# Top-k threshold search re-encoded with a Vector/Scalar split, and the A-mixer query projection sharing its weights across both sequence halves

A Trainium2 kernel in Tile, reviewed for correctness before it was run.

## The reference

~~~python
import jax, jax.numpy as jnp
from jax import lax
import numpy as np
D_MODEL = 1024
BATCH = 1
SEQ = 1024
DEPTH = 2
N_MIXERS = 3
BLOCK = 128
ROPE_THETA = 500000.0
ROPE_FRAC = 4
EPS = 1e-6
NEG_INF = -1e30
A_HEADS = 8
A_QK_DIM = 128
A_ROPE_DIM = A_QK_DIM // ROPE_FRAC
A_NOPE_DIM = A_QK_DIM - A_ROPE_DIM
A_V_DIM = 128
A_KV_RANK = 256
IDX_HEADS = 16
IDX_DIM = 64
TOPK_MAX = 256
B_HEADS = 16
B_KV_HEADS = 4
B_HEAD_DIM = 64
B_WINDOW = 128
C_HEADS = 8
C_HEAD_DIM = 128
C_BRANCHES = ((128, 1), (512, 4), (2048, 16))
MEM_LEN = 256
MEM_HEADS = 4
MEM_HEAD_DIM = 64
MEM_WIDTH = MEM_HEADS * MEM_HEAD_DIM
D_FF = 2816
CONV_WIDTH = 3
MIX_WIDTH = 1024
OUT_IN = MIX_WIDTH + MEM_WIDTH
A_SPLITS = (A_HEADS * A_QK_DIM, A_KV_RANK, A_ROPE_DIM, IDX_HEADS * IDX_DIM, IDX_DIM, IDX_HEADS, MEM_WIDTH)
B_SPLITS = (B_HEADS * B_HEAD_DIM, B_KV_HEADS * B_HEAD_DIM, B_KV_HEADS * B_HEAD_DIM, MEM_WIDTH)
C_SPLITS = (C_HEADS * C_HEAD_DIM, C_HEADS * C_HEAD_DIM, C_HEADS * C_HEAD_DIM, MEM_WIDTH)
N_A = len(range(0, DEPTH, N_MIXERS))
N_B = len(range(1, DEPTH, N_MIXERS))
N_C = len(range(2, DEPTH, N_MIXERS))
kernel_name = 'hybrid_dsa_swa_dilated_memory_convffn'
def rmsnorm(x, g):
    xf = x.astype(jnp.float32)
    y = xf * lax.rsqrt(jnp.mean(xf * xf, axis=-1, keepdims=True) + EPS)
    return (y * g.astype(jnp.float32)).astype(x.dtype)
def split_cols(t, sizes):
    return jnp.split(t, np.cumsum(sizes)[:-1].tolist(), axis=-1)
def rope_tables(positions, rot_dim):
    inv = ROPE_THETA ** (-jnp.arange(0, rot_dim, 2, dtype=jnp.float32) / rot_dim)
    ang = positions.astype(jnp.float32)[..., None] * inv
    return jnp.cos(ang), jnp.sin(ang)
def apply_partial_rope(x, cos, sin):
    half = cos.shape[-1]
    rot = 2 * half
    xf = x[..., :rot].astype(jnp.float32)
    x1, x2 = xf[..., :half], xf[..., half:]
    c, s = cos[:, :, None, :], sin[:, :, None, :]
    xr = jnp.concatenate([x1 * c - x2 * s, x2 * c + x1 * s], axis=-1).astype(x.dtype)
    return jnp.concatenate([xr, x[..., rot:]], axis=-1)
def banded_window_attention(q, k, v, max_dist, scale, sink=None):
    B, n = q.shape[0], q.shape[1]
    nb = -(-n // BLOCK)
    pad = nb * BLOCK - n
    if pad:
        q = jnp.pad(q, ((0, 0), (0, pad), (0, 0), (0, 0), (0, 0)))
        k = jnp.pad(k, ((0, 0), (0, pad), (0, 0), (0, 0)))
        v = jnp.pad(v, ((0, 0), (0, pad), (0, 0), (0, 0)))
    qb = q.reshape(B, nb, BLOCK, *q.shape[2:])
    kb = k.reshape(B, nb, BLOCK, *k.shape[2:])
    vb = v.reshape(B, nb, BLOCK, *v.shape[2:])
    prev = ((0, 0), (1, 0), (0, 0), (0, 0), (0, 0))
    kk = jnp.concatenate([jnp.pad(kb[:, :-1], prev), kb], axis=2)
    vv = jnp.concatenate([jnp.pad(vb[:, :-1], prev), vb], axis=2)
    s = jnp.einsum('bnqhgd,bnkhd->bnhgqk', qb, kk).astype(jnp.float32) * scale
    qi = jnp.arange(BLOCK)[:, None]
    kj = jnp.arange(2 * BLOCK)[None, :]
    dist = BLOCK + qi - kj
    band = (dist >= 0) & (dist <= max_dist)
    blk = jnp.arange(nb)[:, None, None]
    mask = band[None] & ((blk > 0) | (kj >= BLOCK)[None])
    s = jnp.where(mask[None, :, None, None], s, NEG_INF)
    m = jnp.max(s, axis=-1)
    if sink is not None:
        sk = sink.astype(jnp.float32)[None, None, :, :, None]
        m = jnp.maximum(m, sk)
    p = jnp.exp(s - m[..., None])
    l = jnp.sum(p, axis=-1)
    if sink is not None:
        l = l + jnp.exp(sk - m)
    p = p / l[..., None]
    o = jnp.einsum('bnhgqk,bnkhd->bnqhgd', p, vv.astype(jnp.float32))
    o = o.reshape(B, nb * BLOCK, *o.shape[3:])[:, :n].astype(q.dtype)
    lse = (m + jnp.log(l)).transpose(0, 1, 4, 2, 3)
    lse = lse.reshape(B, nb * BLOCK, *lse.shape[3:])[:, :n]
    return o, lse
def dsa_attention(q_nope, q_rope, c_kv, k_rope, q_idx, k_idx, w_idx, w_uk, w_uv):
    B, S = q_nope.shape[0], q_nope.shape[1]
    topk = min(TOPK_MAX, S // 4)
    nb = S // BLOCK
    scale = A_QK_DIM ** -0.5
    q_lat = jnp.einsum('bshn,rhn->bshr', q_nope, w_uk)
    key_pos = jnp.arange(S)
    def to_blocks(t):
        return t.reshape(B, nb, BLOCK, *t.shape[2:]).swapaxes(0, 1)
    def one_block(args):
        ql, qr, qi, wi, t = args
        dots = jnp.einsum('bqhd,bsd->bqhs', qi, k_idx).astype(jnp.float32)
        score = jnp.einsum('bqhs,bqh->bqs', jax.nn.relu(dots), wi.astype(jnp.float32))
        causal = key_pos[None, :] <= t[:, None]
        score = jnp.where(causal[None], score, -jnp.inf)
        _, idx = lax.top_k(score, topk)
        c_sel = jax.vmap(lambda c, i: c[i])(c_kv, idx)
        kr_sel = jax.vmap(lambda c, i: c[i])(k_rope, idx)
        s = (jnp.einsum('bqhr,bqkr->bqhk', ql, c_sel)
             + jnp.einsum('bqhe,bqke->bqhk', qr, kr_sel)).astype(jnp.float32) * scale
        valid = idx <= t[None, :, None]
        s = jnp.where(valid[:, :, None, :], s, NEG_INF)
        p = jax.nn.softmax(s, axis=-1)
        return jnp.einsum('bqhk,bqkr->bqhr', p, c_sel.astype(jnp.float32)).astype(ql.dtype)
    t_ids = jnp.arange(S).reshape(nb, BLOCK)
    o_lat = lax.map(one_block, (to_blocks(q_lat), to_blocks(q_rope), to_blocks(q_idx), to_blocks(w_idx), t_ids))
    o_lat = o_lat.swapaxes(0, 1).reshape(B, S, A_HEADS, A_KV_RANK)
    return jnp.einsum('bshr,rhv->bshv', o_lat, w_uv)
def mixer_a(h, cos32, sin32, cos16, sin16, w_in, kv_norm, w_uk, w_uv):
    B, S, _ = h.shape
    q, c_kv, k_rope, q_idx, k_idx, w_idx, q_mem = split_cols(h @ w_in, A_SPLITS)
    q = apply_partial_rope(q.reshape(B, S, A_HEADS, A_QK_DIM), cos32, sin32)
    q_rope, q_nope = q[..., :A_ROPE_DIM], q[..., A_ROPE_DIM:]
    k_rope = apply_partial_rope(k_rope[:, :, None, :], cos32, sin32)[:, :, 0]
    c_kv = rmsnorm(c_kv, kv_norm)
    q_idx = apply_partial_rope(q_idx.reshape(B, S, IDX_HEADS, IDX_DIM), cos16, sin16)
    k_idx = apply_partial_rope(k_idx[:, :, None, :], cos16, sin16)[:, :, 0]
    w_idx = w_idx * (IDX_HEADS * IDX_DIM) ** -0.5
    o = dsa_attention(q_nope, q_rope, c_kv, k_rope, q_idx, k_idx, w_idx, w_uk, w_uv)
    return o.reshape(B, S, A_HEADS * A_V_DIM), q_mem
def mixer_b(h, cos16, sin16, w_in, sinks):
    B, S, _ = h.shape
    q, k, v, q_mem = split_cols(h @ w_in, B_SPLITS)
    group = B_HEADS // B_KV_HEADS
    q = apply_partial_rope(q.reshape(B, S, B_HEADS, B_HEAD_DIM), cos16, sin16)
    k = apply_partial_rope(k.reshape(B, S, B_KV_HEADS, B_HEAD_DIM), cos16, sin16)
    v = v.reshape(B, S, B_KV_HEADS, B_HEAD_DIM)
    q = q.reshape(B, S, B_KV_HEADS, group, B_HEAD_DIM)
    o, _ = banded_window_attention(q, k, v, B_WINDOW - 1, B_HEAD_DIM ** -0.5,
                                   sink=sinks.reshape(B_KV_HEADS, group))
    return o.reshape(B, S, B_HEADS * B_HEAD_DIM), q_mem
def dilate(t, d):
    B, S = t.shape[0], t.shape[1]
    return t.reshape(B, S // d, d, *t.shape[2:]).swapaxes(1, 2).reshape(B * d, S // d, *t.shape[2:])
def undilate(t, d, B):
    n = t.shape[1]
    return t.reshape(B, d, n, *t.shape[2:]).swapaxes(1, 2).reshape(B, n * d, *t.shape[2:])
def mixer_c(h, cos32, sin32, w_in):
    B, S, _ = h.shape
    q, k, v, q_mem = split_cols(h @ w_in, C_SPLITS)
    q = apply_partial_rope(q.reshape(B, S, C_HEADS, C_HEAD_DIM), cos32, sin32)
    k = apply_partial_rope(k.reshape(B, S, C_HEADS, C_HEAD_DIM), cos32, sin32)
    v = v.reshape(B, S, C_HEADS, C_HEAD_DIM)
    outs, lses = [], []
    for window, d in C_BRANCHES:
        o_g, lse_g = banded_window_attention(dilate(q, d)[:, :, :, None], dilate(k, d), dilate(v, d),
                                             window // d, C_HEAD_DIM ** -0.5)
        outs.append(undilate(o_g[:, :, :, 0], d, B))
        lses.append(undilate(lse_g[..., 0], d, B))
    alpha = jax.nn.softmax(jnp.stack(lses), axis=0)
    o = jnp.sum(alpha[..., None] * jnp.stack(outs).astype(jnp.float32), axis=0).astype(h.dtype)
    return o.reshape(B, S, C_HEADS * C_HEAD_DIM), q_mem
def memory_cross_attention(q_mem, mem_n, w_mem_kv):
    B, S, _ = q_mem.shape
    k, v = jnp.split(mem_n @ w_mem_kv, 2, axis=-1)
    k = k.reshape(B, -1, MEM_HEADS, MEM_HEAD_DIM)
    v = v.reshape(B, -1, MEM_HEADS, MEM_HEAD_DIM)
    q = q_mem.reshape(B, S, MEM_HEADS, MEM_HEAD_DIM)
    s = jnp.einsum('bshd,bmhd->bhsm', q, k).astype(jnp.float32) * MEM_HEAD_DIM ** -0.5
    p = jax.nn.softmax(s, axis=-1)
    o = jnp.einsum('bhsm,bmhd->bshd', p, v.astype(jnp.float32)).astype(q_mem.dtype)
    return o.reshape(B, S, MEM_WIDTH)
def conv_glu_ffn(h, w_up, conv_w, conv_b, w_down):
    S = h.shape[1]
    a, b = jnp.split(h @ w_up, 2, axis=-1)
    a_pad = jnp.pad(a, ((0, 0), (CONV_WIDTH - 1, 0), (0, 0)))
    a = sum(conv_w[j] * a_pad[:, j:j + S] for j in range(CONV_WIDTH)) + conv_b
    return (jax.nn.silu(a) * b) @ w_down
def setup_inputs(seed: int = 0) -> dict:
    key = jax.random.key(seed)
    ks = iter(jax.random.split(key, 40))
    def w(shape, fan_in):
        return jax.random.normal(next(ks), shape, jnp.float32) * fan_in ** -0.5
    def gain(shape):
        return 1.0 + 0.02 * jax.random.normal(next(ks), shape, jnp.float32)
    x = jax.random.normal(next(ks), (BATCH, SEQ, D_MODEL), jnp.float32)
    mem = jax.random.normal(next(ks), (BATCH, MEM_LEN, D_MODEL), jnp.float32)
    offset = jax.random.randint(next(ks), (BATCH, 1), 0, 4096, dtype=jnp.int32)
    positions = offset + jnp.arange(SEQ, dtype=jnp.int32)[None, :]
    return {
        'x': x, 'mem': mem, 'positions': positions,
        'g_mix': gain((DEPTH, D_MODEL)), 'g_ffn': gain((DEPTH, D_MODEL)),
        'g_mem': gain((D_MODEL,)), 'g_final': gain((D_MODEL,)),
        'w_mem_kv': w((DEPTH, D_MODEL, 2 * MEM_WIDTH), D_MODEL),
        'a_w_in': w((N_A, D_MODEL, sum(A_SPLITS)), D_MODEL),
        'a_kv_norm': gain((N_A, A_KV_RANK)),
        'a_w_uk': w((N_A, A_KV_RANK, A_HEADS, A_NOPE_DIM), A_KV_RANK),
        'a_w_uv': w((N_A, A_KV_RANK, A_HEADS, A_V_DIM), A_KV_RANK),
        'a_w_out': w((N_A, OUT_IN, D_MODEL), OUT_IN),
        'b_w_in': w((N_B, D_MODEL, sum(B_SPLITS)), D_MODEL),
        'b_sinks': 0.5 * jax.random.normal(next(ks), (N_B, B_HEADS), jnp.float32),
        'b_w_out': w((N_B, OUT_IN, D_MODEL), OUT_IN),
        'c_w_in': w((N_C, D_MODEL, sum(C_SPLITS)), D_MODEL),
        'c_w_out': w((N_C, OUT_IN, D_MODEL), OUT_IN),
        'f_w_up': w((DEPTH, D_MODEL, 2 * D_FF), D_MODEL),
        'f_conv_w': w((DEPTH, CONV_WIDTH, D_FF), CONV_WIDTH),
        'f_conv_b': 0.02 * jax.random.normal(next(ks), (DEPTH, D_FF), jnp.float32),
        'f_w_down': w((DEPTH, D_FF, D_MODEL), D_FF),
    }
def reference(x, mem, positions, g_mix, g_ffn, g_mem, g_final, w_mem_kv,
              a_w_in, a_kv_norm, a_w_uk, a_w_uv, a_w_out,
              b_w_in, b_sinks, b_w_out, c_w_in, c_w_out,
              f_w_up, f_conv_w, f_conv_b, f_w_down):
    cos32, sin32 = rope_tables(positions, A_QK_DIM // ROPE_FRAC)
    cos16, sin16 = rope_tables(positions, B_HEAD_DIM // ROPE_FRAC)
    mem_n = rmsnorm(mem, g_mem)
    for i in range(DEPTH):
        kind, j = i % N_MIXERS, i // N_MIXERS
        h = rmsnorm(x, g_mix[i])
        if kind == 0:
            mix, q_mem = mixer_a(h, cos32, sin32, cos16, sin16, a_w_in[j], a_kv_norm[j], a_w_uk[j], a_w_uv[j])
            w_out = a_w_out[j]
        elif kind == 1:
            mix, q_mem = mixer_b(h, cos16, sin16, b_w_in[j], b_sinks[j])
            w_out = b_w_out[j]
        else:
            mix, q_mem = mixer_c(h, cos32, sin32, c_w_in[j])
            w_out = c_w_out[j]
        mem_o = memory_cross_attention(q_mem, mem_n, w_mem_kv[i])
        x = x + jnp.concatenate([mix, mem_o], axis=-1) @ w_out
        x = x + conv_glu_ffn(rmsnorm(x, g_ffn[i]), f_w_up[i], f_conv_w[i], f_conv_b[i], f_w_down[i])
    return rmsnorm(x, g_final)
_drawn_inputs = setup_inputs
def setup_inputs(seed=0):
    import zlib
    import numpy as np
    out = dict(_drawn_inputs(seed))
    spreads = {}
    factors = {'g_mix': 3.67,
     'g_ffn': 2.711,
     'g_mem': 8.0,
     'g_final': 7.517,
     'a_kv_norm': 8.0,
     'b_sinks': 64.0,
     'f_conv_b': 3.889}
    for name, (base, spread) in spreads.items():
        noise = np.random.default_rng([zlib.crc32(name.encode()), seed]).standard_normal(out[name].shape)
        drawn = base * np.exp(spread * noise) if base else spread * noise
        out[name] = __import__('jax').numpy.asarray(drawn.astype(out[name].dtype))
    for name, factor in factors.items():
        out[name] = (out[name] * factor).astype(out[name].dtype)
    return out
~~~

## The kernel before

This version passed the check below.

Parts that the change does not touch are left out, as marked.

~~~python
from collections import deque
import numpy as np
import concourse.bass as bass
from concourse import mybir
from concourse.masks import make_identity
F32 = mybir.dt.float32
R32 = mybir.dt.float32r
I32 = mybir.dt.int32
BF16 = mybir.dt.bfloat16
AF = mybir.ActivationFunctionType
OP = mybir.AluOpType
AX = mybir.AxisListType
D, T, HT, MEM = 1024, 1024, 512, 256
DFF = 2816
NF = DFF // 128
EPS = 1e-6
NEG = -1e30
TOPK = 256
NB = 8
A_SCALE = 128.0 ** -0.5
MAGIC = 12582912.0
TWO_PI = 6.283185307179586
# ... lines 23 to 36 left out
class Weights:
    LOAD, SPLIT = 5, 2
    def __init__(self, t, order):
        self.t, self.order, self.seen = t, order, []
        self.pos = self.loaded = self.ready = 0
# ... lines 42 to 105 left out
    def pump(self):
        n = len(self.order)
        self.load(min(len(self.loads), (self.need[self.pos - 1] if self.pos else 0) + self.ahead))
        while self.ready < min(n, self.pos + self.SPLIT):
            self._split()
    def get(self, *entry):
        if self.order is None:
            self.seen.append(entry)
# ... lines 114 to 130 left out
class Trunk:
    def __init__(self, nc, pools, a, order):
        self.nc, self.a = nc, a
        self.sb, self.cst, self.ps, self.dr = pools
# ... lines 135 to 138 left out
    def t4(self, *shape, dt=F32):
        return self.sb.tile([128, *shape], dt, name="t4", tag="t4", bufs=self.N_T4)
    N_T4 = 51
    def t2(self, *shape, dt=F32):
        return self.sb.tile([128, *shape], dt, name="t2", tag="t2", bufs=4)
    def st(self, n=8):
        return self.sb.tile([128, 8], F32, name="st", tag="st", bufs=24)[:, :n]
    def psS(self):
        return self.ps.tile([128, 1024], F32, name="pS", tag="S", bufs=2)
    def psB(self):
        return self.ps.tile([128, 512], F32, name="pB", tag="B", bufs=4)
    def dma(self, out, in_):
        self.nc.sync.dma_start(out, in_)
    def store(self, key, dst, src):
        self.pending.append((self.clock + self.DEFER, key, dst, src))
    DEFER = 4000
    def flush(self, key):
        n = max((i + 1 for i, p in enumerate(self.pending) if p[1] == key), default=0)
        for _ in range(n):
            _, _, dst, src = self.pending.popleft()
            self.dma(dst, src)
    def load(self, key, dst, src):
        self.flush(key)
        self.dma(dst, src)
# ... lines 163 to 171 left out
    def _advance(self, b):
        try:
            b[2] -= next(b[0])
        except StopIteration:
            self.bg.remove(b)
    def add_bg(self, gen, rate=1.0):
        b = [gen, rate, 0.0]
        self.bg.append(b)
# ... lines 180 to 200 left out
    PIECE = 512
# ... lines 202 to 210 left out
    def constants(self):
        nc, c = self.nc, self.cst
        self.ident = c.tile([128, 128], F32, name="ident")
        if self.w.order is not None:
            make_identity(nc, self.ident)
        self.ones = c.tile([128, 1], F32, name="ones")
        nc.vector.memset(self.ones, 1.0)
        self.kvg = c.tile([128, 2], F32, name="kvg")
        self.conv = c.tile([128, 2, NF, 4], F32, name="conv")
        self.sink = c.tile([128, 16], F32, name="sink")
        self.nsink = c.tile([128, 16], F32, name="nsink")
        self.prev_a = c.tile([128, 2, NF, 2], F32, name="prev_a")
        self.wtok = c.tile([128, NB, 16], F32, name="wtok")
        self.m01 = c.tile([128, 256], F32, name="m01")
# ... lines 225 to 227 left out
        self.band = c.tile([128, 256], F32, name="band")
# ... lines 229 to 233 left out
        self.tri3 = c.tile([128, 128], F32, name="tri3")
# ... lines 235 to 242 left out
    def scratch(self):
        d = self.dr
        self.x_d = [d.tile([128, 8, HT], F32, name=f"x_d{h}") for h in range(2)]
        self.qi_d = d.tile([128, 16, T], F32, name="qi_d")
        self.q_d = d.tile([2, 128, 8, T], F32, name="q_d")
        self.ki_d = d.tile([2, 64, T], F32, name="ki_d")
        self.kr_d = d.tile([2, 32, T], F32, name="kr_d")
        self.qm_d = [d.tile([2, 128, 2, HT], F32, name=f"qm_d{i}") for i in range(4)]
        self.kT_d = [d.tile([128, 2, HT], F32, name=f"kT_d{h}") for h in range(8)]
        self.v_d = [d.tile([2, 128, 4, 256], F32, name=f"v_d{p}") for p in range(4)]
        self.tab_d = d.tile([32, 2, T], F32, name="tab_d")
        self.qB_d = d.tile([128, 16, T], F32, name="qB_d")
        self.kB_d = d.tile([2, 256, T], F32, name="kB_d")
        self.hf_d = [d.tile([128, 2, HT], F32, name=f"hf_d{i}") for i in range(4)]
        self.G_d = [[d.tile([128, 2, HT], F32, name=f"G_d{f}_{h}") for h in range(2)] for f in range(NF)]
    def rope_tables(self):
        nc, a = self.nc, self.a
        pi = self.sb.tile([128, 256], I32, name="pos", tag="t4", bufs=self.N_T4)
# ... lines 261 to 283 left out
        for q in range(4):
            self.dma(self.tab_d[:, :, 256 * q:256 * q + 256], tab[32 * q:32 * q + 32])
    def load_table(self, kind, hf):
        tab = self.t4(2, HT)
        ts = slice(hf * HT, hf * HT + HT)
        for cs in range(2):
            def rows(lo, n, rep, at):
                src = self.tab_d[lo:lo + n, cs, ts]
                if rep > 1:
# ... lines 293 to 327 left out
    def norm_scale(self, acc, n, nfeat, big=False, eng=None):
# ... lines 329 to 333 left out
        s = self.sb.tile([128, 8], I32, name="sti", tag="sti", bufs=2)[:, :nb]
# ... lines 335 to 354 left out
    NEWTON = 3500
    def norm_apply(self, rb, x, gain, per, out, pace=2500, ease=False, keep=None, engs=None):
        nc, hs = self.nc, []
        def lower(i, h, hi):
# ... lines 359 to 388 left out
    def norm_tail(self, acc, x, gain, out, wait=6000, ease=False):
        yield wait
        rb = yield from self.norm_scale(acc, HT, D)
        yield from self.norm_apply(rb, x, gain, 2, out, ease=ease)
    def norm(self, x, gain, out, wait=0, tail=6000, pace=1000, ease=False):
        acc = []
        yield wait
# ... lines 396 to 413 left out
    def scale_of(self, sqs, box, wait=1000):
# ... lines 415 to 419 left out
        yield from self.scale_later(acc, box, wait=1000, big=True)
    def proj(self, out, unit, h, n0=0, n=HT):
        for k in range(8):
            ks = slice(k * 128, k * 128 + 128)
# ... lines 424 to 428 left out
    def pair(self, name, j0, h, n0=0):
        S = self.psS().rearrange("p (j t) -> p j t", j=2)
        for e in range(2):
            self.proj(S[:, e, n0:], self.w.get(name, j0 + e), h, n0, HT - n0)
        return S[:, :, n0:]
    def rope_store(self, key, S, tab, n0, scale, dst):
        nc, n = self.nc, HT - n0
        t1, t2 = self.t4(2, HT)[:, :, n0:], self.t4(2, HT)[:, :, n0:]
# ... lines 437 to 445 left out
        return self.add_bg(rest())
    def store_hl(self, key, src, dst, scale=1.0, in_sbuf=False):
        hi, lo = self.t4(2, HT, dt=R32)[:, :, :src.shape[-1]], self.t4(2, HT, dt=R32)[:, :, :src.shape[-1]]
        if in_sbuf:
# ... lines 450 to 457 left out
    def rotated_rows(self, S, tab, rows, rb=None):
# ... lines 459 to 468 left out
        R = slice(0, rows)
# ... lines 470 to 485 left out
    def store_qmem(self, S, slot, rb=None):
        nc = self.nc
        ev, od = self.t4(2, HT, dt=R32), self.t4(2, HT, dt=R32)
        if rb is not None:
# ... lines 490 to 492 left out
            S = sc
# ... lines 494 to 524 left out
    def mem_kv(self, l):
# ... lines 526 to 529 left out
        for f in range(2):
            u = self.w.get("mem_kv", 4 * l + f)
            yield 3000
            S = self.psB()
# ... lines 534 to 550 left out
        for b in range(2):
            S = self.psB()
# ... lines 553 to 560 left out
    def mem_units(self, slot):
        nc, box = self.nc, {}
        def first(qd, unit):
# ... lines 564 to 569 left out
            for blk in (2 * qd, 2 * qd + 1):
                nm, l, r = self.st(4), self.st(4), self.st(4)
                Pt = self.t4(4, MEM)
                for g in range(2):
                    S = self.psB().rearrange("p (h m) -> p h m", h=2)
# ... lines 575 to 624 left out
    def wout_steps(self, name, cs, get_os, x, final):
        nc, box = self.nc, []
        def step(d):
            n, os = 2 * len(cs), [get_o() for get_o in get_os]
            if d % (8 // n) == 0:
# ... lines 630 to 642 left out
    def ffn(self, l, halves, fold=1, last=None, then=None):
        nc = self.nc
        G = {}
# ... lines 646 to 696 left out
        def down(cs, us, halves):
            end = cs[-1] == NF // 2 - 1
            for hf, x, h, _, hook in halves:
                g = [(gh[:, i], gl[:, i]) for gh, gl in [G.pop((hf, c)) for c in cs] for i in range(2)]
                n = HT // 2 if end and hf == last else HT
                for q in range(HT // n):
                    t = slice(q * n, q * n + n)
                    for dp in range(4):
                        S = self.psS().rearrange("p (k t) -> p k t", k=2)[:, :, t]
# ... lines 706 to 769 left out
    def ffn_up(self, l, h, ready, B, n_std, near_end):
        nc, name = self.nc, f"up{l}"
        def conv(f, hf, a):
# ... lines 773 to 782 left out
            return u
        def keep(f, hf, u):
            t = self.t4(2, HT, dt=R32)
            nc.scalar.copy(t[:, 0], u)
# ... lines 787 to 807 left out
        def group(f):
# ... lines 809 to 844 left out
            yield
            keep(f, 1, ub)
        before = iter(())
        for f in range(n_std, NF):
# ... lines 849 to 859 left out
    AHEAD = 4
    def ffn_down(self, l, xs, G, fetch, hooks, last):
        nc, nch = self.nc, NF // 2
        def down(c, us, g, hf):
            end = c == nch - 1
            n = HT // 2 if end and hf == last else HT
            for q in range(HT // n):
                t = slice(q * n, q * n + n)
                for dp in range(4):
                    S = self.psS().rearrange("p (k t) -> p k t", k=2)[:, :, t]
                    for e in range(2):
                        ds = slice((2 * dp + e) * 128, (2 * dp + e) * 128 + 128)
                        for i, (u, gt) in enumerate(zip(us, g)):
                            self.mm3(S[:, e], (u[0][:, ds], u[1][:, ds]), (gt[:, 0, t], gt[:, 1, t]), i == 0, i == 1)
                        self.tick(1280 * n / HT)
# ... lines 875 to 878 left out
        def weights(c):
            return [self.w.get(f"down{l}", 2 * c + i) for i in range(2)]
        for c in range(nch - 2):
            us = weights(c)
            for hf in range(2):
                if c + 1 + hf < nch:
                    fetch(c + 1, hf)
                down(c, us, G.pop((c, hf)), hf)
        us = [weights(c) for c in (nch - 2, nch - 1)]
        for hf in range(2):
            fetch(nch - 1, hf)
        for hf in range(2):
            for c, u in zip((nch - 2, nch - 1), us):
                down(c, u, G.pop((c, hf)), hf)
    def a_small(self, hf, h):
        S = self.psB()
        self.proj(S, self.w.get("a_in", 0), h)
        return S
    def a_small_done(self, hf, S, tab, rb=None):
        nc = self.nc
        ts = slice(hf * HT, hf * HT + HT)
        def rest():
            sm, parts = yield from self.rotated_rows(S, tab, 32, rb)
            for hl, (r, z) in enumerate(parts):
                r, z = r.bitcast(F32), z.bitcast(F32)
                self.store("ki", self.ki_d[hl, 0:8, ts], r[16:24, 0])
                self.store("ki", self.ki_d[hl, 8:16, ts], r[16:24, 1])
                self.store("ki", self.ki_d[hl, 16:64, ts], z[80:128])
                self.store("kr", self.kr_d[hl, 0:16, ts], r[0:16, 0])
                self.store("kr", self.kr_d[hl, 16:32, ts], r[0:16, 1])
            yield 1000
            Tp = self.psB()
# ... lines 911 to 915 left out
            self.load_kidx(hf)
        b = self.add_bg(rest())
        self._advance(b)
        return b
    def a_qidx(self, hf, h, tab, then=lambda: None):
        n0 = 256 if hf == 0 else 0
        tq = slice(hf * HT + n0, hf * HT + HT)
        for j in (0, 2, 4, 6):
            def dst(hl, e, j=j + 0):
                at = hl * 64 + (j + e) * 8
                return self.qi_d[at:at + 8].rearrange("i h t -> (i h) t")[:, tq]
            S = self.pair("a_in", 1 + j, h, n0)
            if j == 0:
                then()
                self.rope_store("qi", S, tab, n0, 1.0, dst)
            else:
                self.store_hl("qi", S, dst)
    def a_latent(self, hf, h, rb=None, then=lambda: None):
        nc = self.nc
        S = self.pair("a_in", 9, h)
        then()
        cf = self.t4(2, HT)
        if rb is None:
            nc.scalar.copy(cf, S)
        else:
            for e in range(2):
                nc.vector.tensor_tensor(cf[:, e], S[:, e], rb[0], op=OP.mult)
        def latent_norm():
            yield 3500
            acc = []
            self.norm_add(acc, cf.rearrange("p k n -> p (k n)"), True)
            yield 4500
            r = yield from self.norm_scale(acc, HT, 256)
            out = []
            yield from self.norm_apply(r, [cf], self.kvg, 2, out)
            self.cn[hf] = out[0]
        return self.add_bg(latent_norm())
    def a_q(self, hf, h, tab):
        ts = slice(hf * HT, hf * HT + HT)
        for j in (6, 0, 2, 4):
            def dst(hl, e, j=j + 0):
                at = (j + e) * 16
                return self.q_d[hl, at:at + 16].rearrange("i h t -> (i h) t")[:, ts]
            S = self.pair("a_in", 11 + j, h)
            if j == 6:
                self.rope_store("q", S, tab, 0, 1.0, dst)
            else:
                self.store_hl("q", S, dst)
    def a_first(self, raw, rb):
        S = self.psS().rearrange("p (j t) -> p j t", j=2)
        us = [self.w.get("a_in", 19 + e) for e in range(2)]
        for i in range(4):
            for e in range(2):
                for k in (2 * i, 2 * i + 1):
                    ks = slice(k * 128, k * 128 + 128)
                    self.mm3(S[:, e], (us[e][0][:, ks], us[e][1][:, ks]),
                             (raw[i][0][:, k % 2], raw[i][1][:, k % 2]), k == 0, k == 7)
            self.tick(2600)
        return S
    def load_kidx(self, hf):
        if hf == 0:
            self.ki = [self.t4(T, dt=R32) for _ in range(2)]
        ts = slice(hf * HT, hf * HT + HT)
        for hl in range(2):
            for dup in range(2):
                self.load("ki", self.ki[hl][64 * dup:64 * dup + 64, ts].bitcast(F32), self.ki_d[hl, :, ts])
    def load_qidx(self, blk, g):
        q = self.t4(8, 128, dt=R32)
        self.load("qi", q.bitcast(F32), self.qi_d[:, 8 * g:8 * g + 8, blk * 128:blk * 128 + 128])
        return q
    def indexer(self, blks):
        nc = self.nc
        todo = [(b, g) for b in blks for g in range(2)]
        q = self.load_qidx(*todo[0])
        yield 3000
        for k, (blk, g) in enumerate(todo):
            nxt = self.load_qidx(*todo[k + 1]) if k + 1 < len(todo) else None
            n = (blk + 1) * 128
            pieces = [(0, min(n, 512))] + ([(512, n)] if n > 512 else [])
            if g == 0:
                self.work[blk] = self.t4(1024)
            work = self.work[blk]
            for e in range(8):
                hd = 8 * g + e
                Sp = [self.psB() for _ in pieces]
                for i in range(2):
                    for p, (s0, s1) in zip(Sp, pieces):
                        nc.tensor.matmul(p[:, :s1 - s0], q[:, e], self.ki[i][:, s0:s1], start=i == 0, stop=i == 1)
                tmp = self.t4(1024)
                for p, (s0, s1) in zip(Sp, pieces):
                    nc.scalar.activation(tmp[:, s0:s1], p[:, :s1 - s0], AF.Relu)
                wv = self.wtok[:, blk, hd:hd + 1]
                if hd == 0:
                    nc.vector.tensor_scalar(work[:, :n], tmp[:, :n], wv, 1.0, op0=OP.mult, op1=OP.mult)
                else:
                    nc.vector.scalar_tensor_tensor(work[:, :n], tmp[:, :n], wv, work[:, :n], op0=OP.mult, op1=OP.add)
                yield 1.05 * n + 100
            if g:
                dg = work[:, blk * 128:n]
                nc.vector.tensor_tensor(dg, dg, self.tri3, op=OP.add)
            q = nxt
    def topk(self, blks, pace, act=()):
        nc, nb = self.nc, len(blks)
        wks = [self.work[b][:, :(b + 1) * 128] for b in blks]
        ints = self.sb.tile([128, 6, 4], I32, name="ti", tag="ti", bufs=2)
        found, flip, cand, keep, less, pick = [ints[:, i, :nb] for i in range(6)]
        floats = self.sb.tile([128, 5, 4], F32, name="tc", tag="tc", bufs=2)
        cnt, need, reach, low, high = [floats[:, i, :nb] for i in range(5)]
        order = [i for i in range(nb) if blks[i] not in act]
        order[1:1] = [i for i in range(nb) if blks[i] in act]
        def hits(tag):
            return self.sb.tile([128, 1024], BF16, name=tag, tag=tag, bufs=1)
        def count(i, op):
            nc.vector.tensor_scalar(hits("hit")[:, :(blks[i] + 1) * 128], wks[i], cand[:, i:i + 1].bitcast(F32), 0.0,
                                    op0=op, op1=OP.add, accum_out=cnt[:, i:i + 1])
        def counts():
            if act:
                nc.vector.tensor_scalar(less, cand, -(1 << 31), None, op0=OP.bitwise_xor)
            for i in order:
                if blks[i] in act:
                    nc.scalar.activation(hits("sign")[:, :(blks[i] + 1) * 128], wks[i], AF.Sign,
                                         bias=less[:, i:i + 1].bitcast(F32), accum_out=cnt[:, i:i + 1])
                else:
                    count(i, OP.is_ge)
                yield pace
        for i, b in enumerate(blks):
            nc.vector.memset(need[:, i:i + 1], float(2 * TOPK - 1 - (b + 1) * 128 if b in act else TOPK))
        nc.vector.memset(found, 0)
        nc.vector.memset(cand, 0)
        yield from counts()
        nc.vector.tensor_tensor(reach, cnt, need, op=OP.is_lt)
        nc.vector.tensor_scalar(flip, reach, -1.0, 0.0, op0=OP.mult, op1=OP.add)
        for bit in range(30, -1, -1):
            nc.vector.scalar_tensor_tensor(cand, found, 1 << bit, flip, op0=OP.bitwise_or, op1=OP.bitwise_xor)
            yield from counts()
            if act:
                nc.vector.tensor_tensor(reach, cnt, need, op=OP.is_ge)
                nc.vector.tensor_scalar(keep, reach, float(1 << bit), 0.0, op0=OP.mult, op1=OP.add)
            else:
                nc.vector.tensor_scalar(keep, cnt, float(TOPK), float(1 << bit), op0=OP.is_ge, op1=OP.mult)
            nc.vector.tensor_tensor(found, found, keep, op=OP.bitwise_or)
        nc.vector.tensor_tensor(cand, found, flip, op=OP.bitwise_xor)
        for i in range(nb):
            count(i, OP.is_gt)
            yield pace
        for i, (b, wk) in enumerate(zip(blks, wks)):
            if b in act:
                c = cand[:, i:i + 1]
                far = self.t4(1024)[:, :(b + 1) * 128]
                for end, side, away, near in ((low, OP.is_le, 3.4e38, OP.min), (high, OP.is_gt, -3.4e38, OP.max)):
                    nc.vector.tensor_scalar(far, wk, c.bitcast(F32), away, op0=side, op1=OP.mult)
                    yield 1.6 * (b + 1) * 128
                    nc.vector.tensor_tensor_reduce(far, far, wk, 1.0, away, op0=OP.add, op1=near,
                                                   accum_out=end[:, i:i + 1])
                    yield 1.6 * (b + 1) * 128
                lo, hi, p = low[:, i:i + 1].bitcast(I32), high[:, i:i + 1].bitcast(I32), pick[:, i:i + 1]
                nc.vector.tensor_scalar(p, cnt[:, i:i + 1], float(TOPK), -1.0, op0=OP.is_ge, op1=OP.mult)
                nc.vector.tensor_tensor(c, lo, hi, op=OP.bitwise_xor)
                nc.vector.tensor_tensor(c, c, p, op=OP.bitwise_and)
                nc.vector.tensor_tensor(c, c, hi, op=OP.bitwise_xor)
                yield 1.6 * (b + 1) * 128
                count(i, OP.is_gt)
                yield 1.6 * (b + 1) * 128
        nc.vector.tensor_scalar(cnt, cnt, -1.0, float(TOPK), op0=OP.mult, op1=OP.add)
        for i, wk in enumerate(wks):
            n = (blks[i] + 1) * 128
            eq, rank = self.t4(1024)[:, :n], self.t4(1024)[:, :n]
            v = cand[:, i:i + 1].bitcast(F32)
            nc.vector.tensor_scalar(eq, wk, v, 1.0, op0=OP.is_equal, op1=OP.mult)
            yield 0.8 * n
            nc.vector.tensor_tensor_scan(rank, eq, eq, 0.0, op0=OP.add, op1=OP.max)
            yield 2 * 0.8 * n
            nc.vector.scalar_tensor_tensor(rank, rank, cnt[:, i:i + 1], eq, op0=OP.is_le, op1=OP.mult)
            yield 2 * 0.8 * n
            nc.vector.scalar_tensor_tensor(wk, wk, v, rank, op0=OP.is_le, op1=OP.subtract)
# ... lines 1091 to 1093 left out
    def pipeline(self, units, lag, arrivals, rate=None, todo=(), urgent={}):
        n = len(units) + lag
        queue, due = deque(), 0.0
        for i in range(n):
            queue.extend(arrivals.get(i, ()))
            queue.extendleft(reversed(urgent.get(i, ())))
            if rate:
                due = min(due + rate[i], len(queue))
                quota = int(due)
                due -= quota
            else:
                upto = min([k for k in arrivals if k > i] + [n])
                quota = -(-len(queue) // (upto - i))
            gens = []
            if i >= lag:
                gens.append(units[i - lag].second())
            if i < len(units) and not units[i].begun:
                if units[i].before:
                    units[i].before()
# ... lines 1113 to 1129 left out
    def attn_a(self, hf):
        nc = self.nc
        kT, V, oT, Q, todo = {}, {}, {}, {}, []
        ts = slice(hf * HT, hf * HT + HT)
        cn = self.cn[hf]
        def kv_steps(p):
            box = []
            def load(e):
                hd = 2 * p + e
                kT[hd] = [self.t4(2, HT, dt=R32) for _ in range(hf + 1)]
                q = Q[hd] = self.t4(2, HT, dt=R32)
                self.load("q", q.bitcast(F32), self.q_d[:, :, hd, ts].rearrange("l p t -> p l t"))
                self.load("kr", kT[hd][hf][96:128].bitcast(F32), self.kr_d[:, :, ts].rearrange("l p t -> p l t"))
                if hf:
                    self.load("kT", kT[hd][0].bitcast(F32), self.kT_d[hd])
# ... lines 1145 to 1150 left out
            def kstep(e):
                if not box:
                    box.append(self.w.get("ukv", p))
                u, hd = box[0], 2 * p + e
                kt = kT[hd][hf]
                Dp = self.psB()
                for c in range(2):
                    us = slice(c * 448 + e * 96, c * 448 + e * 96 + 96)
                    self.mm3(Dp[0:96], (u[0][:, us], u[1][:, us]), (cn[0][:, c], cn[1][:, c]), c == 0, c == 1)
                self.evac_hl(kt[0:96, 0], kt[0:96, 1], Dp[0:96])
                if not hf:
                    self.store("kT", self.kT_d[hd], kt.bitcast(F32))
                return 1300
# ... lines 1164 to 1180 left out
        def first(p, hd, qd, unit):
            unit.P, sts = [], []
            for bb in range(2):
                blk = 4 * hf + 2 * qd + bb
                n = (blk + 1) * 128
                S = self.psB() if unit.early and n <= 512 else self.psS()
# ... lines 1187 to 1248 left out
    READ, AVC, KV = 5, 0, 2
    def run_a(self, hf, att, x, mem, bm, final):
        units, kv_steps, oT, todo = att
        lag = 2
# ... lines 1253 to 1265 left out
    def win_b(self, hf, h):
# ... lines 1267 to 1273 left out
        S = self.pair("b_in", 0, h)
# ... lines 1275 to 1317 left out
        for j in range(0, 8, 2):
            S = self.pair("b_in", 4 + j, h)
# ... lines 1320 to 1328 left out
    def attn_b(self, hf, x, final, todo):
# ... lines 1330 to 1335 left out
        def first(g, i, unit):
# ... lines 1337 to 1342 left out
            S = self.psS().rearrange("p (h m) -> p h m", h=4)
# ... lines 1344 to 1375 left out
        def second(g, i, unit):
# ... lines 1377 to 1391 left out
            yield 1300
        def values(g, i, blk, parts, pts):
            Op = self.psB()
            for m in parts:
                kb = blk - 1 + m
                v = self.vB[kb // 4][kb % 4 // 2][:, kb % 2, g].rearrange("p l d -> p (l d)")
                for hl in range(2):
                    nc.tensor.matmul(Op, v, pts[m][:, hl], start=m == parts[0] and hl == 0, stop=m == 1 and hl == 1)
            oh, ol = oT[g]
            O4 = Op.rearrange("p (f e q) -> p f e q", f=2, e=2)
            ts = slice(i * 128, i * 128 + 128)
            ob = self.t2(2, 128)
            os_ = [ob[64 * e:64 * e + 64] for e in range(2)]
            for e in range(2):
                nc.scalar.copy(os_[e], O4[0:64, :, e])
            for e in range(2):
                nc.vector.tensor_tensor(os_[e], os_[e], O4[64:128, :, e], op=OP.add)
            todo.insert(0, lambda: self.split(oh[:, :, ts], ol[:, :, ts], ob))
        units = [Unit(first, second, g, i) for g in range(4) for i in range(4)]
        outs = [self.wout_steps("b_out", (g, g + 1), [lambda g=g: oT[g], lambda g=g: oT[g + 1]], x, final if g else None)
                for g in (0, 2)]
        return units, outs, load_q
    def load_x(self, src):
# ... lines 1415 to 1419 left out
        return x
    def store_x(self, x, dst):
        for i in range(4):
            self.dma(dst[:, 2 * i:2 * i + 2], x[i])
            yield 4000
    def squares(self, x):
# ... lines 1426 to 1440 left out
    def run(self):
        nc, a = self.nc, self.a
        self.exps = []
        self.cn, self.work, self.vB, self.qm, self.marks = {}, {}, {}, {}, set()
        self.scratch()
        self.dma_first()
# ... lines 1447 to 1459 left out
        for i in range(4):
            self.gained(x0[i], g[:, 0], i, raw)
            if i < 2 and self.w.order:
                self.w._split()
            if i in (0, 3):
# ... lines 1465 to 1469 left out
        self.load_constants()
        h0, rb, h1 = [], [], []
        def first_norms():
            yield from self.scale_later(acc, rb, wait=8500)
            yield from self.norm_apply(rb[0], x0, g[:, 0], 2, h0, 1500)
        bn = self.add_bg(first_norms())
        Sq = self.a_first(raw, rb)
        def first_qmem():
            while not rb:
                self.tick(100)
            self.store_qmem(Sq, 0, rb[0])
        bgs = [self.a_latent(0, raw, rb, first_qmem)]
        tabs = self.load_table("small", 0), self.load_table("q16", 0)
        Ss = self.a_small(0, raw)
        while len(h0) < 4:
            self.tick(100)
        x0 = acc = None
        self.a_small_done(0, Ss, tabs[0], rb[0])
        x1 = self.load_x(a["x"][1])
        b1 = self.add_bg(self.norm(x1, g[:, 0], h1, 1000, 6000, 700))
        def memory():
            yield from self.mem_norm()
            yield from self.mem_kv(0)
            del self.mn
        self.a_qidx(0, h0, tabs[1])
        self.finish_bg(bn)
        bm = self.add_bg(memory(), 0.62)
        tabs = self.load_table("small", 1), self.load_table("q16", 1)
        def index():
            yield 12864
            yield from self.indexer((2, 3))
            bt.append(self.add_bg(self.topk((2, 3), 1400)))
            while "qi1" not in self.marks:
                yield 500
            yield 9000
            be[1] = 0.65
            yield from self.indexer((4, 5, 6, 7))
            late.append(self.add_bg(self.topk((4, 5, 6, 7), 2400, (6, 7))))
        late = []
        bt = []
        be = self.add_bg(index(), 1.0)
        self.finish_bg(b1)
        del x1
        bgs.append(self.a_small_done(1, self.a_small(1, h1), tabs[0]))
        self.a_qidx(1, h1, tabs[1])
        del tabs
        self.marks.add("qi1")
        self.finish_bg(bm)
        mem = self.mem_units(0)
        tab = self.load_table("q32", 0)
        bgs.append(self.a_latent(1, h1))
        self.a_q(0, h0, tab)
        tab = self.load_table("q32", 1)
        del h0
        bm = self.add_bg(self.whole(mem[0]))
        self.a_q(1, h1, tab)
        self.finish_bg(*bgs, be)
        late = late[0]
        att = self.attn_a(0)
        att[0][2].early = True
        att[0][2].before = lambda: self.finish_bg(*bt)
        ba = self.add_bg(self.begin_a(att))
        self.store_qmem(self.pair("a_in", 19, h1), 1)
        del h1, tab
        self.finish_bg(ba)
        late[1] = 1.0
        mem_o = mem[1]
        def topk_on():
            late[1] = 1.056
            yield 0
        for hf in range(2):
            x = self.load_x(a["x"][hf])
            sqs, h, hook = self.prepare(x, g[:, 3])
            last = self.run_a(hf, att, x, mem_o, bm, hook)
            late[1] = 0.0
            self.every(last)
            rb = []
            bn = self.add_bg(self.chain([lambda: self.scale_of(sqs, rb, 1000), topk_on]))
            acc, hook = self.squares(x)
            if hf == 0:
                mem = self.mem_units(1)
                def memory():
                    while late in self.bg:
                        yield 1000
                    self.load_qmem(1)
                    yield 9000
                    yield from self.whole(mem[0], 2200)
                def then():
                    nonlocal att
                    att = self.attn_a(1)
                    bt.append(self.add_bg(self.spread(self.chain([lambda: iter([4000]), lambda: self.begin_a(att)]), 2950)))
                bm, bt = self.add_bg(memory()), []
            else:
                hB0 = []
                def norm0():
                    yield 55000
                    x0 = self.load_x(self.x_d[0])
                    yield from self.norm(x0, g[:, 1], hB0, 5000, 6000, 4000, True)
                b0 = self.add_bg(norm0())
                def mem_kv():
                    yield 120000
                    yield from self.mem_norm()
                    yield 3000
                    yield from self.mem_kv(1)
                    del self.mn
                bt = [self.add_bg(mem_kv(), 0.8)]
            self.ffn(0, [(hf, x, h, rb, hook)], then=then if hf == 0 else None)
            self.finish_bg(bn, late, *bt)
            if hf == 0:
                self.add_bg(self.store_x(x, self.x_d[0]))
                mem_o = mem[1]
        self.finish_bg(b0)
        del h, att
        x1, hB1 = x, []
        b1 = self.add_bg(self.norm_tail(acc, x1, g[:, 1], hB1))
        for _ in self.win_b(0, hB0):
            pass
        self.finish_bg(b1)
        bx = self.add_bg(self.store_x(x1, self.x_d[1]))
        del hB0, x1, x
        mem, mem1 = self.mem_units(2), self.mem_units(3)
        nc.vector.tensor_scalar(self.nsink, self.sink, -1.0, 1.0, op0=OP.mult, op1=OP.mult)
        w = self.win_b(1, hB1)
        next(w)
        bm = self.add_bg(self.whole(mem[0] + mem1[0], 1050))
        bm[2] = -1500
        next(w)
        self.finish_bg(bm)
        acc0, todo = [], []
        x0 = LazyX(lambda: self.load_x(self.x_d[0]))
        u0, outs0, lq0 = self.attn_b(0, x0, None, todo)
        lq0(0)
        bb = self.add_bg(self.spread(self.chain([lambda: iter([6000])] + [u.first for u in u0[:2]]), 1500))
        for _ in w:
            pass
        x0[0]
        self.finish_bg(bb, bx)
        del hB1
        x1 = LazyX(lambda: self.load_x(self.x_d[1]))
        sqs, hook1 = [], None
        def hook1(d, q=0):
# ... lines 1611 to 1614 left out
        u1, outs1, lq1 = self.attn_b(1, x1, hook1, todo)
        h0, h1, hf1, rb0, rb1, B = [], [], [], [], [], []
        def norm_h0():
            yield from self.norm_apply(rb0[0], x0, g[:, 4], 2, h0, 2500, keep=lambda i, t: self.store("hf", self.hf_d[i], t))
            yield from self.store_x(x0, self.x_d[0])
            x0.x = None
        def norm_h1():
            yield from self.scale_of(sqs, rb1, 1000)
            del sqs[:]
            yield from self.norm_apply(rb1[0], x1, g[:, 4], 2, h1, 2000, keep=lambda i, t: hf1.append(t),
                                       engs=nc.vector)
            yield from self.store_x(x1, self.x_d[1])
            x1.x = None
        u0[2].before = lambda: x1[0]
        u1[0].before = lambda: lq1(0)
        def early_squares():
            for i in range(4):
                yield 7000
                self.norm_add(acc0, x0[i].rearrange("p k n -> p (k n)"), i == 3)
        u1[10].before = lambda: self.add_bg(early_squares())
        lag = 3
        arrivals = {2: self.wout_steps("b_out", [4], [mem[1]], x0, None) +
                    self.wout_steps("b_out", [4], [mem1[1]], x1, None)}
        for i, out in enumerate(outs0 + outs1):
            arrivals[8 * i + 10 + lag] = out
        self.w.ahead = 3
        self.pipeline(u0 + u1, lag, arrivals, [1.5] * (lag + 9) + [1.0] * 40, todo)
        self.w.ahead = self.w.LOAD
        b0 = self.add_bg(self.chain([lambda: self.scale_later(acc0, rb0, wait=0), norm_h0]))
        self.every(outs1[1])
        del u0, u1, outs0, outs1, out, arrivals
# ... lines 1646 to 1690 left out
    def dma_first(self):
        self.gains = self.cst.tile([128, 6, 8], F32, name="gains")
# ... lines 1693 to 1710 left out
    def spread(gen, least):
        for ns in gen:
            yield max(ns, least)
    def whole(self, units, least=2500):
        return self.spread(self.chain([u.first for u in units] + [u.second for u in units]), least)
class LazyX:
# ... lines 1717 to 1726 left out
def trunk(tc, a):
# ... lines 1728 to 1730 left out
    with tc.tile_pool(name="sb", bufs=1) as sb, tc.tile_pool(name="cst", bufs=1) as cst, \
            tc.tile_pool(name="ps", bufs=1, space=bass.MemoryType.PSUM) as ps, \
            tc.tile_pool(name="dr", bufs=1, space=bass.MemoryType.DRAM) as dr, tc.manual_schedule():
# ... lines 1734 to 1793 left out
def kernel(**inputs):
# ... lines 1795 to 1800 left out
    for name, arr in _pack(host).items():
        arr = np.ascontiguousarray(arr)
        arrays[f"in_{name}"] = arr
        aps[name] = nc.dram_tensor(f"in_{name}", arr.shape, mybir.dt.from_np(arr.dtype), kind="ExternalInput").ap()
    aps["out"] = nc.dram_tensor("out_0", (2, 128, 8, HT), F32, kind="ExternalOutput").ap()
# ... lines 1806 to 1811 left out
~~~

## The change

The threshold search keeps one candidate word per row and updates it in place with a compare-and-multiply and a double xor. Blocks counted by Vector and blocks counted by Scalar step separately. Scalar blocks hold the negated candidate, ready to be the Sign bias, and are padded to a common width so that one bound serves them all; block 3 also moves to Scalar. The query projection fetches each weight pair once and applies it to both halves, starting the memory-attention work before its last pair.

~~~diff
--- before.py
+++ after.py
@@ -949,19 +949,28 @@
             out = []
             yield from self.norm_apply(r, [cf], self.kvg, 2, out)
             self.cn[hf] = out[0]
         return self.add_bg(latent_norm())
-    def a_q(self, hf, h, tab):
-        ts = slice(hf * HT, hf * HT + HT)
+    def a_q(self, hs, between):
+        tabs = [self.load_table("q32", 0)]
         for j in (6, 0, 2, 4):
-            def dst(hl, e, j=j + 0):
-                at = (j + e) * 16
-                return self.q_d[hl, at:at + 16].rearrange("i h t -> (i h) t")[:, ts]
-            S = self.pair("a_in", 11 + j, h)
-            if j == 6:
-                self.rope_store("q", S, tab, 0, 1.0, dst)
-            else:
-                self.store_hl("q", S, dst)
+            us = [self.w.get("a_in", 11 + j + e) for e in range(2)]
+            for hf, h in enumerate(hs):
+                ts = slice(hf * HT, hf * HT + HT)
+                def dst(hl, e, j=j + 0, ts=ts):
+                    at = (j + e) * 16
+                    return self.q_d[hl, at:at + 16].rearrange("i h t -> (i h) t")[:, ts]
+                S = self.psS().rearrange("p (j t) -> p j t", j=2)
+                for e in range(2):
+                    self.proj(S[:, e], us[e], h)
+                if j == 6:
+                    self.rope_store("q", S, tabs[hf], 0, 1.0, dst)
+                    if not hf:
+                        tabs.append(self.load_table("q32", 1))
+                else:
+                    self.store_hl("q", S, dst)
+            if j == 2:
+                between()
     def a_first(self, raw, rb):
         S = self.psS().rearrange("p (j t) -> p j t", j=2)
         us = [self.w.get("a_in", 19 + e) for e in range(2)]
         for i in range(4):
@@ -1015,47 +1024,51 @@
                 nc.vector.tensor_tensor(dg, dg, self.tri3, op=OP.add)
             q = nxt
     def topk(self, blks, pace, act=()):
         nc, nb = self.nc, len(blks)
+        own = [b for b in blks if b not in act]
+        blks = own + [b for b in blks if b in act]
         wks = [self.work[b][:, :(b + 1) * 128] for b in blks]
-        ints = self.sb.tile([128, 6, 4], I32, name="ti", tag="ti", bufs=2)
-        found, flip, cand, keep, less, pick = [ints[:, i, :nb] for i in range(6)]
-        floats = self.sb.tile([128, 5, 4], F32, name="tc", tag="tc", bufs=2)
-        cnt, need, reach, low, high = [floats[:, i, :nb] for i in range(5)]
-        order = [i for i in range(nb) if blks[i] not in act]
-        order[1:1] = [i for i in range(nb) if blks[i] in act]
+        ints = self.sb.tile([128, 3, 4], I32, name="ti", tag="ti", bufs=2)
+        cand, drop, pick = [ints[:, i, :nb] for i in range(3)]
+        floats = self.sb.tile([128, 3, 4], F32, name="tc", tag="tc", bufs=2)
+        cnt, low, high = [floats[:, i, :nb] for i in range(3)]
+        wide = (max(act) + 1) * 128 if act else 0
+        parts = [(slice(0, len(own)), TOPK), (slice(len(own), nb), 2 * TOPK - 1 - wide)]
         def hits(tag):
             return self.sb.tile([128, 1024], BF16, name=tag, tag=tag, bufs=1)
         def count(i, op):
             nc.vector.tensor_scalar(hits("hit")[:, :(blks[i] + 1) * 128], wks[i], cand[:, i:i + 1].bitcast(F32), 0.0,
                                     op0=op, op1=OP.add, accum_out=cnt[:, i:i + 1])
-        def counts():
+        nc.vector.memset(cand, 0)
+        if act:
+            nc.vector.tensor_scalar(cand[:, len(own):], cand[:, len(own):], -(1 << 31), None, op0=OP.bitwise_xor)
+            for b in act:
+                if (b + 1) * 128 < wide:
+                    nc.gpsimd.memset(self.work[b][:, (b + 1) * 128:wide], -3e38)
+        def step(bit, part):
+            at, need = part
+            nc.vector.tensor_scalar(drop[:, at], cnt[:, at], float(need), float(1 << bit) if bit < 31 else -1.0,
+                                    op0=OP.is_lt, op1=OP.mult)
+            nc.vector.scalar_tensor_tensor(cand[:, at], drop[:, at], 1 << bit >> 1, cand[:, at],
+                                           op0=OP.bitwise_xor, op1=OP.bitwise_xor)
+        for bit in range(31, -1, -1):
+            for k in range(max(len(own), nb - len(own))):
+                if len(own) + k < nb:
+                    i = len(own) + k
+                    nc.scalar.activation(hits("sign")[:, :wide], self.work[blks[i]][:, :wide], AF.Sign,
+                                         bias=cand[:, i:i + 1].bitcast(F32), accum_out=cnt[:, i:i + 1])
+                if k < len(own):
+                    count(k, OP.is_ge)
+                yield pace
+            if own:
+                step(bit, parts[0])
+                yield pace
             if act:
-                nc.vector.tensor_scalar(less, cand, -(1 << 31), None, op0=OP.bitwise_xor)
-            for i in order:
-                if blks[i] in act:
-                    nc.scalar.activation(hits("sign")[:, :(blks[i] + 1) * 128], wks[i], AF.Sign,
-                                         bias=less[:, i:i + 1].bitcast(F32), accum_out=cnt[:, i:i + 1])
-                else:
-                    count(i, OP.is_ge)
+                step(bit, parts[-1])
                 yield pace
-        for i, b in enumerate(blks):
-            nc.vector.memset(need[:, i:i + 1], float(2 * TOPK - 1 - (b + 1) * 128 if b in act else TOPK))
-        nc.vector.memset(found, 0)
-        nc.vector.memset(cand, 0)
-        yield from counts()
-        nc.vector.tensor_tensor(reach, cnt, need, op=OP.is_lt)
-        nc.vector.tensor_scalar(flip, reach, -1.0, 0.0, op0=OP.mult, op1=OP.add)
-        for bit in range(30, -1, -1):
-            nc.vector.scalar_tensor_tensor(cand, found, 1 << bit, flip, op0=OP.bitwise_or, op1=OP.bitwise_xor)
-            yield from counts()
-            if act:
-                nc.vector.tensor_tensor(reach, cnt, need, op=OP.is_ge)
-                nc.vector.tensor_scalar(keep, reach, float(1 << bit), 0.0, op0=OP.mult, op1=OP.add)
-            else:
-                nc.vector.tensor_scalar(keep, cnt, float(TOPK), float(1 << bit), op0=OP.is_ge, op1=OP.mult)
-            nc.vector.tensor_tensor(found, found, keep, op=OP.bitwise_or)
-        nc.vector.tensor_tensor(cand, found, flip, op=OP.bitwise_xor)
+        if act:
+            nc.vector.tensor_scalar(cand[:, len(own):], cand[:, len(own):], -(1 << 31), None, op0=OP.bitwise_xor)
         for i in range(nb):
             count(i, OP.is_gt)
             yield pace
         for i, (b, wk) in enumerate(zip(blks, wks)):
@@ -1497,9 +1510,9 @@
         tabs = self.load_table("small", 1), self.load_table("q16", 1)
         def index():
             yield 12864
             yield from self.indexer((2, 3))
-            bt.append(self.add_bg(self.topk((2, 3), 1400)))
+            bt.append(self.add_bg(self.topk((2, 3), 1400, (3,))))
             while "qi1" not in self.marks:
                 yield 500
             yield 9000
             be[1] = 0.65
@@ -1515,23 +1528,21 @@
         del tabs
         self.marks.add("qi1")
         self.finish_bg(bm)
         mem = self.mem_units(0)
-        tab = self.load_table("q32", 0)
         bgs.append(self.a_latent(1, h1))
-        self.a_q(0, h0, tab)
-        tab = self.load_table("q32", 1)
+        reads = []
+        self.a_q((h0, h1), lambda: reads.append(self.add_bg(self.whole(mem[0]))))
+        bm = reads[0]
         del h0
-        bm = self.add_bg(self.whole(mem[0]))
-        self.a_q(1, h1, tab)
         self.finish_bg(*bgs, be)
         late = late[0]
         att = self.attn_a(0)
         att[0][2].early = True
         att[0][2].before = lambda: self.finish_bg(*bt)
         ba = self.add_bg(self.begin_a(att))
         self.store_qmem(self.pair("a_in", 19, h1), 1)
-        del h1, tab
+        del h1
         self.finish_bg(ba)
         late[1] = 1.0
         mem_o = mem[1]
         def topk_on():
~~~

## The check

The check is the build for the chip, then a run in the instruction-level simulator with its race detector on. The run must end, and the outputs must be finite and agree with the reference within bounds. The ways it can end:

A. it passes
B. a data race: two accesses to the same memory (SBUF, PSUM or DRAM) that nothing orders, a PSUM bank conflict among them
C. a semaphore race: a wait that different increments can meet, or an increment or clear that is not ordered with a wait and can change what the wait sees
D. deadlock or hang: instructions wait on each other for ever, whether the build finds the cycle, the simulator stops, or the run times out
E. NaN or inf turns up in an output or on the way
F. wrong values: finite, but they differ from the reference by more than the check allows
G. a read of memory that was never written or still holds another tile's data, or an access out of bounds
H. the build refuses the kernel: no space, an operand or instruction that the hardware rules do not allow, or a check of the builder such as low-precision accumulation
I. the chip stops the program with an error

## The review, before the run

**Search encoding, Vector blocks.** `cand` starts at 0 and bit 31 counts `x >= 0`.
- If too few, `drop` is -1 and `cand` becomes `~(1<<30)` = 0xBFFFFFFF. Otherwise it becomes `1<<30`. The old code formed the same first candidates with `flip`.
- At bit b, `drop` is `1<<b` on failure. The xor removes the tested bit and sets `1<<b>>1`.
- At bit 0 the next bit is 0, so `cand` ends as the old `found ^ flip`.
- `float(1<<bit)` is at most 2^30, an exact power of two, and converts to int32 exactly. Both -1.0 and -0.0 convert correctly. The old `keep` and `pick` already used this compare-multiply-to-int form.

**Scalar blocks.** `cand` starts at 0x80000000 and holds the negated threshold. Xor with the sign bit commutes with every step, and the sign is restored before `count(i, OP.is_gt)`.
- The sign sum is 2G+E-width, for G values above the threshold and E equal to it. The bound `2 * TOPK - 1 - wide` is -1 at width 512 and -513 at width 1024.
- Block 6 is 896 wide and is padded to 1024 with -3e38. Each pad adds -1, so the shared bound is right.
- Pad plus bias stays finite, because candidates do not come near 1e38 for ordinary scores.
- Ties can leave the threshold one step low, for example G=254 and E=2 at the true value. The retained `low`/`high` correction repairs that, and block 3 now runs it too.

**Initialisation and indexing.** Each round writes all `nb` columns of `cnt` before `step` reads them. `wks`, `blks` and the columns all follow the same `own` + `act` order. `pick`, `low` and `high` are written per Scalar column before use. The only new columns read are `work[6][:, 896:1024]`, written by the GpSimd memset.

**Ordering.** Cross-engine accesses to `cnt`, `cand` and `work` are tile accesses, so the framework orders them. Two searches may overlap; `ti` and `tc` have two buffers. `hit` and `sign` have one each and are dropped after every instruction. The integer and float scratch tiles shrink, so SBUF demand there falls.

**Projection.** `tabs[1]` is appended before half 1 reads it. `dst` binds both `j` and `ts`. `proj` receives the operands that `pair` gave it. Only two `S` tiles rotate, with the same distance between reuses as before. The weight order is recorded through `seen`, so single fetches change the plan consistently. Query stores and loads still share key "q", and `load` flushes pending stores first. `between` runs exactly once, at `j == 2`, so `reads[0]` exists.

**Least trusted: the 51 `t4` slots during `a_q`.** Before, `del h0` came ahead of `whole(mem[0])` and of the second half's projection. Now both `h0` and `h1` (about 8 tiles each, as hi and lo) stay live into the last trip of `a_q`.
- Both weight units of a pair are held, about two more tiles.
- The memory units start while `h0` is live, with one pair left on both halves, so `Pt` and its inputs overlap it.
- The indexer may hold six `work` tiles, two `ki` tiles and its query tiles.
- The (2, 3) search now yields three times per bit at pace 1400, about 134 µs against about 90. Its `far`, `eq` and `rank` tiles may therefore fall in this window.

A rough sum comes close to 51 and could exceed it. The hidden weight and memory code decides that. The late start of `between` limits the overlap, and nothing shown proves exhaustion.

The arithmetic closes and the ordering is the framework's, so a pass is more likely than a slot deadlock.

Chances: A 66%, B 4%, C 1%, D 15%, E 2%, F 5%, G 3%, H 3%, I 1%.

Forecast: A

## The result

The version passed the check. It also gave the right result on a Trainium2 chip.

## Why

The run ended, the race detector was quiet and the values agreed. A run on a Trainium2 chip also gave the right result. The explanation below is read from the code; no variant was run.

**The search still walks the same candidates.** On Vector columns, round 31 gives `drop` 0 or -1, and the double xor with `1 << bit >> 1` yields 0x40000000 or 0xBFFFFFFF. The old `found`/`flip` pair produced the same two words. In later rounds a failed test makes `drop` equal to the tested bit. The xor undoes that bit and toggles the next one, which is right in both sign branches. Round 0 shifts to 0, so no stray bit remains. Stopping one round early would leave the low bit untested, and shifting by the wrong amount would toggle the wrong bit (not run).

**Scalar columns hold the negated word.** They start at 0x80000000, and every later step is an xor, so the sign bit stays flipped throughout. The xor with `-(1 << 31)` after the loop comes before `count(i, OP.is_gt)`. Without it the final counts would compare against minus the threshold (not run).

**One bound serves blocks 6 and 7.** The sign sum is 2G + E - width, for G values above the threshold and E equal to it. With `wide` = 1024 the bound is 511 - 1024 = -513. Block 6 has 896 real columns, and the memset fills columns 896 to 1023 with -3e38, so each pad adds -1 and 2G + E >= 511 is tested.

If 896 columns were scanned against -513, the test would be 2G + E >= 383, near the 192nd largest value. The `low`/`high` repair moves only to a neighbouring value and could not recover that (not run). `wks` keeps width 896, so the later exact counts never see the pads. Block 3 has `wide` = 512, needs no pad and gets a bound of -1.

**Ties remain covered.** With G = 254 and E = 2 the Scalar test rejects the true value, and the search ends just below it. The `is_gt` count is then 256, `pick` is -1 and `low` is taken. Block 3 gets this repair because the tail tests `b in act`.

**Order of accesses.** In each round the counts are emitted before `step`, which reads `cnt`, and `step` rewrites `cand` before the next round's counts. These are tile accesses, so the framework adds the waits, the GpSimd memset of `work` included. `hit` and `sign` are written and never read. Both calls already list their own blocks first, so the new sort of `blks` changes no column.

**The projection.** Each weight pair is fetched once and serves both halves. `def dst(hl, e, j=j + 0, ts=ts)` binds the half's columns at definition. `rope_store` finishes in a background generator, so an unbound `ts` could send half 0's rows to half 1's columns (not run). `tabs.append(self.load_table("q32", 1))` runs after half 0 and before half 1 reads `tabs[hf]`. `between()` runs once, in the third of four trips (6, 0, 2, 4), so `reads[0]` exists.

**Slots.** `h0` and `h1` now live together into the last trip of `a_q`. The build found no cycle, so the 51 `t4` slots sufficed in the order the code emits. How many remained free is not shown. The evidence also does not say whether ties or the negative branch occurred in the data.

## On a chip

The Trainium skill measures, in "VectorE: DVE Perf Modes", the stale read of a [P,1] statistic between two Vector instructions with no wait; the `cnt` to `drop` step is also a Vector read of a value that a Vector instruction has just accumulated, though it reads `cnt` as a tensor and not as a per-partition scalar, and the framework is relied on for the wait. Here the chip run gave the right result, so neither that nor the Sign counting spoiled the values in the run reported.

## The review in hindsight

The forecast was right. The deciding step was the algebra: "The sign sum is 2G+E-width", followed by "Each pad adds -1, so the shared bound is right". Together with the walk through bits 31, b and 0, this closed the places where a silent wrong answer was likeliest.

The slot worry was a fair place to put the remaining doubt, and the review said that nothing shown proved exhaustion. Its real flaw is "A rough sum comes close to 51 and could exceed it": no sum is written out. The "about two more tiles" for weights also enters that tally, although no printed line says that weight units use the `t4` tag.

One closure was available and missed. Both calls, `(2, 3)` with `(3,)` and `(4, 5, 6, 7)` with `(6, 7)`, already list their own blocks first. The reordering of `blks` is therefore the identity, and the column order needed no trust.

## What to carry to other kernels

When a bitwise search is re-encoded, work the first round, a middle round and the last round by hand in both sign branches, and check that any flipped sign is restored before the word is used as a value. When differing widths share one bound, count what each pad element adds and confirm that later exact passes still use the true width. When a loop is interchanged to share an operand, check that closures run later bind every loop variable, and list which tiles now live together.
